# A change to a kernel

A Trainium2 kernel in raw Bass. Each change is traced through the code before it is run; then its result is given, and at the end why.

## The inputs

From the reference program:

~~~python
D_MODEL = 1024
BATCH = 1
SEQ = 512
DEPTH = 2
CHUNK = 64
Q_BLOCK = 128
EPS = 1e-6
NEG_INF = -1e30
MLA_HEADS = 8
QK_NOPE = 64
QK_ROPE = 32
V_HEAD = 64
Q_LORA = 256
KV_LORA = 128
ROPE_THETA = 10000.0
MLA_WIDTH = MLA_HEADS * V_HEAD
POOL_WINDOWS = (2, 4, 8, 16)
POOL_GROUPS = 4
POOL_GROUP_DIM = 64
POOL_WIDTH = POOL_GROUPS * POOL_GROUP_DIM
POOL_MAX_WIN = 16
SGU_BLOCK = 128
SGU_GROUPS = 4
SGU_GROUP_DIM = 64
SGU_WIDTH = SGU_GROUPS * SGU_GROUP_DIM
CONV_K = 3
CONV_WIDTH = 256
N_BRANCH = 4
D_FF = ((8 * D_MODEL + 3 * 256 - 1) // (3 * 256)) * 256
IN_SIZES = (Q_LORA, KV_LORA, QK_ROPE, POOL_WIDTH, SGU_WIDTH, SGU_WIDTH,
            CONV_WIDTH, CONV_WIDTH, CONV_WIDTH, N_BRANCH * D_MODEL)
IN_WIDTH = sum(IN_SIZES)
DEPTH_2 = 1
GRID_W = 64
CTX_LEN = 256
NA_HEADS = 8
NA_HEAD_DIM = 64
NA_WIN_ROWS = 8
NA_WIN_COLS = 16
GLA_HEADS = 4
GLA_DK = 64
GLA_DV = 128
GLA_GATE_RANK = 16
GLA_GATE_TAU = 16.0
GLA_LOG_ALPHA_MIN = -1.0
GLA_CHUNK = 64
N_MOD = 6
def setup_inputs(seed=0):
    out = dict(first_inputs(seed))
    for name, value in second_inputs(seed + 1).items():
        if name != "x":
            out[name + "_2"] = value
    return out
def setup_inputs(seed=0):
    import zlib
    import numpy as np
    out = dict(_drawn_inputs(seed))
    spreads = {}
    factors = {'g_cq': 7.263,
     'g_ckv': 4.575,
     'ctx_2': 5.787,
     'c_ctx_2': 3.493,
     'b_mod_2': 6.276,
     'norm1_g_2': 8.0,
     'norm2_g_2': 8.0,
     'na_q_norm_g_2': 8.0,
     'na_k_norm_g_2': 8.0,
     'na_rpb_2': 8.0,
     'gla_w_alpha_2': 6.223,
     'gla_b_alpha_2': 4.224,
     'gla_norm_g_2': 8.0,
     'w_branch_na_2': 2.981}
    for name, (base, spread) in spreads.items():
        noise = np.random.default_rng([zlib.crc32(name.encode()), seed]).standard_normal(out[name].shape)
        drawn = base * np.exp(spread * noise) if base else spread * noise
        out[name] = __import__('jax').numpy.asarray(drawn.astype(out[name].dtype))
    for name, factor in factors.items():
        out[name] = (out[name] * factor).astype(out[name].dtype)
    return out
~~~

## The kernel

This version passes the check below. Parts that the changes do not touch are left out, as marked.

~~~python
import numpy as np
import concourse.bass as bass
from concourse import mybir
from contextlib import ExitStack
F32 = mybir.dt.float32
F32R = mybir.dt.float32r
ALU = mybir.AluOpType
ACT = mybir.ActivationFunctionType
AXX = mybir.AxisListType.X
P, S, D, KT, TT = 128, 512, 1024, 8, 4
DEPTH, HEADS, FT, CTX = 2, 8, 22, 256
EPS = 1e-6
SCALE_MLA = (64 + 32) ** -0.5
BL = 140
B_CQ, B_KR, B_PIN, B_SU, B_SV, B_CVC, B_CVX, B_CVB = 0, 3, 5, 7, 9, 11, 13, 15
B_UQN, B_UQR, B_UKV, B_HEAD, B_BRA, B_OUT, B_FFN, B_DOWN = 17, 18, 19, 20, 52, 64, 72, 116
# ... lines 17 to 59 left out
S_GLA, S_NAQ, S_NAK, S_BA, S_WA, N_SECOND = 1426, 1427, 1428, 1429, 1433, 1433 + 512
M_SHIFT1, M_GATE1, M_SHIFT2, M_SHIFT1C = (0, 0), (0, 8), (0, 16), (0, 24)
M_SCALE1, M_SCALE2, M_GATE2, M_SCALE1C = (1, 0), (1, 8), (1, 16), (1, 24)
G_PRE_MIX, G_CQ, G_CKV, POOL_SCALE, G_SGU, CONV_W, G_POST_MIX, G_PRE_FFN, G_POST_FFN = 0, 8, 10, 11, 13, 15, 21, 29, 37
W_POOL, W_SGU, B_SGU, N_PARAM = 45, 45 + 256, 45 + 256 + 512, 45 + 256 + 512 + 256
C_IDENT, C_ONES, C_ROPE, C_INV, C_WIN, C_EPS, C_MASKQ, C_MASKK, N_CONST = 0, 128, 256, 768, 800, 802, 803, 931, 1059
class Count:
    def __init__(self, sem):
        self.sem, self.base, self.n, self.outer = sem, 0, 0, []
    def inc(self, ins):
        ins.then_inc(self.sem, 1)
        self.n += 1
    def value(self):
        return self.base + self.n
# ... lines 74 to 76 left out
    def leave(self, rounds):
        base, n, per = self.outer.pop()
        assert self.n == per, (self.sem, self.n, per)
        self.base, self.n = base, n + per * rounds
def build(nc, io):
    NB = io["weights"].shape[0]
    ctx = ExitStack()
    with ctx:
# ... lines 85 to 93 left out
        resid = keep("resid", [P, KT, S])
        act_hi_at, act_lo_at = top[0], top[0] + KT * S * 4
        act_hi, act_lo = keep("act_hi", [P, KT, S], F32R), keep("act_lo", [P, KT, S], F32R)
        w_raw = keep("w_raw", [P, 2, 1024])
        w_hi, w_lo = keep("w_hi", [P, 2, 1024], F32R), keep("w_lo", [P, 2, 1024], F32R)
        tmp = keep("tmp", [P, 4, S])
# ... lines 100 to 149 left out
        mrg_hi, mrg_lo = at("mrg_hi", [P, KT, S], phase, F32R), merge("mrg_lo", [P, KT, S], F32R)
        rows, rows_pos = region(phase)
        f_hi = at("f_hi", [P, FT, S], rows_pos[0], F32R)
        f_lo = at("f_lo", [P, FT, S], rows_pos[0] + FT * S * 4, F32R)
        y = at("y", [P, KT, S], act_hi_at)
# ... lines 155 to 165 stand in the diff
        ctx_tok = at("ctx_tok", [P, 2, D], second_at - 8 * KB)
        assert second_at - 8 * KB >= phase + 96 * KB and second_at >= phase + 105 * KB, (second_at - phase) / KB
        def lay(name, shape, kb, dt=F32):
            return at(name, shape, phase + kb * KB, dt)
        k_na, v_na = lay("k_na", [P, 4, 768], 0), lay("v_na", [P, 6, S], 12)
# ... lines 171 to 184 left out
        bias = lay("bias", [P, 2, 16, 64], 48)
# ... lines 186 to 198 left out
        ident, ones = const[:, C_IDENT:C_IDENT + P], const[:, C_ONES:C_ONES + P]
        rope = const[:, C_ROPE:C_ROPE + S]
        inv16 = const[:, C_INV:C_INV + 32].rearrange("p (c t) -> p c t", c=2)
        eps = const[:, C_EPS:C_EPS + 1]
# ... lines 203 to 205 left out
        def col(start, j):
            return params[:, start + j:start + j + 1]
        bank = [ctx.enter_context(nc.psum_tensor(f"bank{i}", [P, 512], F32)) for i in range(8)]
        def sem(name):
            return ctx.enter_context(nc.semaphore(name))
        const_loaded, params_loaded, x_loaded = sem("const_loaded"), sem("params_loaded"), sem("x_loaded")
        raw_loaded = [sem("raw_loaded0"), sem("raw_loaded1")]
        hi_split, blocks_split, blocks_done = sem("hi_split"), sem("blocks_split"), sem("blocks_done")
        bank_free = [sem(f"bank_free{b}") for b in range(8)]
        x_turned, x_ready = sem("x_turned"), sem("x_ready")
        y_sq, y_sum, ss_done, root_done, spread_done, bc_done = (sem(n) for n in (
            "y_sq", "y_sum", "ss_done", "root_done", "spread_done", "bc_done"))
        x_sq, x_summed, x_root = sem("x_sq"), sem("x_summed"), sem("x_root")
        t_ready, hi_ready, lo_ready = sem("t_ready"), sem("hi_ready"), sem("lo_ready")
        cq_ss, cq_root, cq_spread, cq_bc, cqn_t, cqn_hi, cqn_lo = (sem(n) for n in (
            "cq_ss", "cq_root", "cq_spread", "cq_bc", "cqn_t", "cqn_hi", "cqn_lo"))
        pooled_ready, sv_root, vn_ready, conv_ready, small_done, sgu_ready, br_hi_ready, br_lo_ready, q_rope_ready, \
            k_rope_ready = (sem(n) for n in (
                "pooled_ready", "sv_root", "vn_ready", "conv_ready", "small_done", "sgu_ready", "br_hi_ready",
                "br_lo_ready", "q_rope_ready", "k_rope_ready"))
        staged, scored, negmax_ready, prob_ready, prob_turned, prob_t_ready, pv_done, acc_ready = (sem(n) for n in (
# ... lines 227 to 233 stand in the diff
        mod_loaded = [sem("mod_loaded0"), sem("mod_loaded1")]
        ctx_loaded, second_loaded, part_done = sem("ctx_loaded"), sem("second_loaded"), sem("part_done")
        ctx_ss, ctx_root, ctx_t, ctx_hi, ctx_lo = (sem(n) for n in ("ctx_ss", "ctx_root", "ctx_t", "ctx_hi", "ctx_lo"))
        neg_ready, exp_ready, ln_ready, totals_ready, decay_ready, exps_ready, exp_step, exps_done, kend_ready, \
            qk_ready = (sem(n) for n in (
                "neg_ready", "exp_ready", "ln_ready", "totals_ready", "decay_ready", "exps_ready", "exp_step",
                "exps_done", "kend_ready", "qk_ready"))
        k_rope_2, q_rope_2, k_root, k_spread, q_root, o_root, o_spread, att_ready, y_t, y_hi_ready, y_lo_ready = (
            sem(n) for n in ("k_rope_2", "q_rope_2", "k_root", "k_spread", "q_root", "o_root", "o_spread", "att_ready",
                             "y_t", "y_hi_ready", "y_lo_ready"))
        bias_loaded = [sem("bias_loaded0"), sem("bias_loaded1")]
        na_staged, na_scored, na_negmax, na_prob_ready, na_turned, na_prob_t_ready, na_pv, bias_used = (
            sem(n) for n in ("na_staged", "na_scored", "na_negmax", "na_prob_ready", "na_turned", "na_prob_t_ready",
                             "na_pv", "bias_used"))
        k_squares = sem("k_squares")
        def ready(eng, name):
            if name in BLOCK_OF:
                eng.wait_ge(blocks_done, BLOCK_OF[name])
# ... lines 252 to 257 left out
        def use(stage, b, k, l):
            return BANK_USES[b] * l + FIRST_USE[stage][b] + k
# ... lines 260 to 285 left out
        def _(pool):
            def split(b, j):
# ... lines 288 to 290 left out
                nc.gpsimd.tensor_tensor(w_lo[:, j, :], w_raw[:, j, :], w_hi[:, j, :].bitcast(F32),
                                        ALU.subtract).then_inc(blocks_split, 1)
# ... lines 293 to 298 left out
            with pool.Fori(1, NB // 2) as i:
                for j in range(2):
                    pool.wait_ge(raw_loaded[j], 16 * i + 16)
                    pool.wait_ge(blocks_done, 2 * i + j - 1)
                    split(2 * i + j, j)
            for b in range(NB // 2 * 2, NB):
                pool.wait_ge(raw_loaded[b % 2], 16 * (b // 2 + 1))
                pool.wait_ge(blocks_done, b - 1)
                split(b, b % 2)
        @block.tensor
        def _(pe):
            mm = nc.tensor.matmul
            def product(out, slot, tile, a_hi, a_lo, start, stop):
                w = slice(tile * P, tile * P + P)
                mm(out, w_hi[:, slot, w], a_hi, start=start, stop=False)
                mm(out, w_hi[:, slot, w], a_lo, start=False, stop=False)
                return mm(out, w_lo[:, slot, w], a_hi, start=False, stop=stop)
            def product_tok(out, slot, cols, a_hi, a_lo, start, stop):
                mm(out, a_hi, w_hi[:, slot, cols], start=start, stop=False)
                mm(out, a_lo, w_hi[:, slot, cols], start=False, stop=False)
                return mm(out, a_hi, w_lo[:, slot, cols], start=False, stop=stop)
# ... lines 320 to 323 left out
            def y_norm_sums(n):
                pe.wait_ge(y_sum, 8 * n + 8 + 2)
                for tt in range(TT):
                    last = mm(bank[7][:, tt:tt + 1], sum_sq[:, tt * P:tt * P + P], ones[:, 0:1], start=True, stop=True)
                last.then_inc(ss_done, 1)
            def y_norm_spread(n):
                pe.wait_ge(spread_done, n + 1)
# ... lines 331 to 340 stand in the diff
                mm(out, w_hi[:, slot, tile * P:tile * P + P], rows_hi, start=start, stop=False)
                mm(out, w_hi[:, slot, tile * P:tile * P + P], rows_lo, start=False, stop=False)
            def low_part(out, slot, tile, rows_hi, stop):
                return mm(out, w_lo[:, slot, tile * P:tile * P + P], rows_hi, start=False, stop=stop)
            def block_product(b, out, slot, rows_hi, rows_lo, ks, start=True, stop=True):
                pe.wait_ge(hi_split, b + 1)
                for t, k in enumerate(ks):
                    high_parts(out, slot, t, rows_hi[:, k, :], rows_lo[:, k, :], start and t == 0)
                take(b)
                for t, k in enumerate(ks):
                    last = low_part(out, slot, t, rows_hi[:, k, :], stop and k == ks[-1])
                last.then_inc(blocks_done, 1)
            def full(b, out, slot):
                block_product(b, out, slot, act_hi, act_lo, range(KT))
            def half_full(b, out, slot, half):
                if half == 0:
                    pe.wait_ge(hi_split, b + 1)
                    for k in range(KT):
                        mm(out, w_hi[:, slot, k * P:k * P + P], act_hi[:, k, :], start=(k == 0), stop=False)
                    for k in range(4):
                        mm(out, w_hi[:, slot, k * P:k * P + P], act_lo[:, k, :], start=False, stop=False)
                else:
                    for k in range(4, KT):
                        mm(out, w_hi[:, slot, k * P:k * P + P], act_lo[:, k, :], start=False, stop=False)
                    take(b)
# ... lines 366 to 372 stand in the diff
                for k in range(KT):
                    pe.wait_ge(lo_ready, lo0 + k + 1)
# ... lines 375 to 391 stand in the diff
                with pe.Fori(0, 2) as i:
                    for m in range(4):
                        free(m, down_ordinal(m) + i)
                        for part in range(3):
                            pe.wait_ge(f_lo_ready, f0 + 2 + (16 if part < 2 else FT))
                            block_product(b0 + 2 * FT + 12 * i + 3 * m + part, bank[m][:, :], (3 * m + part + odd) % 2,
                                          f_hi, f_lo, range(8 * part, min(8 * part + 8, FT)), part == 0, part == 2)
            def merging(l, b_bra, which, at, odd=0):
# ... lines 400 to 406 left out
                with pe.Fori(0, 2) as i:
                    for pr in range(2):
                        b0 = b_bra + 6 * i + 3 * pr
# ... lines 410 to 420 left out
                        last.then_inc(blocks_done, 1)
            def w_out(l, b_out, which, at, odd=0):
# ... lines 423 to 433 left out
                for last in lasts:
                    last.then_inc(blocks_done, 1)
# ... lines 436 to 440 left out
            for k in range(KT):
                if k >= 4:
                    pe.wait_ge(x_ready, k - 3)
# ... lines 444 to 447 left out
            pe.wait_ge(x_ready, KT)
            x_norm_sums(0)
            with pe.Fori(0, DEPTH) as l:
# ... lines 451 to 456 left out
                for half in range(2):
# ... lines 458 to 461 left out
                    last.then_inc(blocks_done, 1)
                for u in range(4, 8):
                    full(BL * l + B_PIN + u - 4, early_bank(u)[:, :], (B_PIN + u - 4) % 2)
                    if u == 5:
                        for v in range(3):
                            pe.wait_ge(bank_free[v], use("early", v, 0, l) + 2)
# ... lines 468 to 475 left out
                for half in range(2):
# ... lines 477 to 484 left out
                    last.then_inc(blocks_done, 1)
# ... lines 486 to 493 left out
                for part, b in ((0, B_UQN), (1, B_UQR)):
# ... lines 495 to 499 left out
                    last.then_inc(blocks_done, 1)
# ... lines 501 to 508 left out
                last.then_inc(blocks_done, 1)
# ... lines 510 to 525 left out
                with pe.Fori(0, HEADS // 2) as i:
                    for s in range(2):
                        h = 8 * l + 2 * i + s
                        b0 = BL * l + B_HEAD + 8 * i + 4 * s
# ... lines 530 to 550 left out
                        take(b0 + 3)
# ... lines 552 to 556 left out
                        last.then_inc(blocks_done, 1)
# ... lines 558 to 560 left out
                            for kt in range(qt + 1):
                                at_t = (kt * TT - kt * (kt - 1) // 2 + qt - kt) * P
                                last = mm(bank[3][:, qt * 64:qt * 64 + 64], prob_t[:, at_t:at_t + P],
                                          v_tok[:, kt, 2 * i + s, :], start=(kt == 0), stop=(kt == qt))
                        last.then_inc(pv_done, 1)
                merging(l, BL * l + B_BRA, use, merge_1)
# ... lines 567 to 574 stand in the diff
                        last = mm(bank[5][:, j:j + 1], mod_acc[:, j, :], ones[:, 0:1], start=True, stop=True)
                    return last
                pe.wait_ge(mod_summed, 32 * l + 32)
                mod_sums(0, 6)
                y_norm_spread(2 * l + 1)
                mod_sums(6, 2)
                x_norm_sums(2 * l + 2, lambda k: mod_sums(8 + 2 * k, 2) if k < KT - 1 else None)
# ... lines 582 to 587 left out
            def context(name_c, slot, lo=False):
# ... lines 589 to 593 left out
                last.then_inc(blocks_done, 1)
# ... lines 595 to 602 left out
            def values(rel, name):
                for part_ in range(4):
# ... lines 605 to 615 left out
                    last.then_inc(blocks_done, 1)
# ... lines 617 to 771 left out
            with pe.Fori(0, 2) as i:
                for pr in range(2):
                    b0 = B2_NA + 6 * i + 3 * pr
                    slot = (B2_NA + 3 * pr) % 2
                    for s in range(2):
# ... lines 777 to 827 left out
                        else:
                            gla_branch(1, 0, use_2("na", 0, 4 * i + 2 * pr + 1, 0)).then_inc(blocks_done, 1)
# ... lines 830 to 838 left out
            for b in range(4):
                pe.wait_ge(bank_free[b], use_2("down", b, 0, 0) + 3)
# ... lines 841 to 848 left out
        def _(act):
            run = nc.scalar.activation
            def evacuated(u, l):
                act.wait_ge(bank_free[u % 4], use("early", u % 4, u // 4, l) + 2)
            def rows_out(n, b0, per):
                with act.Fori(0, 2) as i:
                    for m in range(4):
                        act.wait_ge(blocks_done, b0 + per * (4 * i + m + 1))
                        act.wait_ge(y_sum, 8 * n + 4 * i + m + 1)
                        run(squares[m % 2], bank[m][:, :], ACT.Square).then_inc(y_sq, 1)
                        run(y[:, 4 * i + m, :], bank[m][:, :], ACT.Copy).then_inc(bank_free[m], 1)
            def y_norm(n):
                act.wait_ge(ss_done, n + 1)
                run(root[:, 0:4], bank[7][:, 0:4], ACT.Sqrt, bias=eps, scale=1.0 / D).then_inc(root_done, 1)
            def x_squares(n, updated):
                for k in range(KT):
                    updated(k)
                    act.wait_ge(x_summed, 8 * n + k + 1)
# ... lines 867 to 873 stand in the diff
                    run(act_hi[:, k, :], tmp[:, k % 4, :], ACT.Copy).then_inc(hi_ready, 1)
            def ffn(b0, ordinal, f0):
                with act.Fori(0, FT // 2) as i:
                    for j in range(2):
# ... lines 878 to 883 stand in the diff
                for f in range(4):
                    act.wait_ge(turned, 4 * l + f + 1)
                    run(at_hi[:, f, :], bank[f][:, :], ACT.Copy).then_inc(turn_hi, 1)
                with act.Fori(0, 2) as i:
                    for pr in range(2):
                        b0 = b_bra + 6 * i + 3 * pr
                        for j in range(2):
                            act.wait_ge(blocks_done, b0 + j + 1)
                            act.wait_ge(bank_free[2 + j], which("bra", 2 + j, 2 * i + pr, l) + 1)
                            run(gates[:, j, :], bank[j][:, :], ACT.Sigmoid).then_inc(bank_free[j], 1)
                        for j in range(2):
                            m = 4 * i + 2 * pr + j
                            act.wait_ge(mrg_ready, 8 * l + m + 1)
                            run(m_hi[:, m, :], tmp[:, 2 + j, :], ACT.Copy).then_inc(mrg_hi_ready, 1)
# ... lines 898 to 900 left out
            act.wait_ge(const_loaded, 16)
            act.wait_ge(cs_loaded, 16)
            run(cs[:, :, :], cs[:, :, :], ACT.Silu).then_inc(cs_ready, 1)
            x_squares(0, lambda k: act.wait_ge(x_ready, k + 1))
            x_norm(0)
            with act.Fori(0, DEPTH) as l:
                act.wait_ge(x_ready, 16 * l + 8)
                act.dma_start(params[:, :], io["params"][l]).then_inc(params_loaded, 16)
                apply_hi(2 * l)
                for u in range(3):
                    act.wait_ge(blocks_done, BL * l + B_CQ + u + 1)
                    run(cq_raw[:, u, :], bank[u][:, :], ACT.Copy)
                    run(tmp[:, u, :], bank[u][:, :], ACT.Square).then_inc(bank_free[u], 1)
                for u in (4, 5):
                    act.wait_ge(blocks_done, BL * l + B_PIN + u - 3)
                    run(pin[:, u - 4, 16:], bank[u % 4][:, :], ACT.Copy).then_inc(bank_free[u % 4], 1)
                act.wait_ge(cq_ss, l + 1)
                run(root_c[:, 0:4], bank[7][:, 0:4], ACT.Sqrt, bias=eps, scale=1.0 / 256)
                run(root_c[:, 4:8], bank[7][:, 4:8], ACT.Sqrt, bias=eps, scale=1.0 / 128).then_inc(cq_root, 1)
                for u in (6, 7):
                    act.wait_ge(blocks_done, BL * l + B_PIN + u - 3)
                    run(s_u[:, u - 6, :], bank[u % 4][:, :], ACT.Copy).then_inc(bank_free[u % 4], 1)
                act.wait_ge(blocks_done, BL * l + B_SV + 2)
                for tt in range(TT):
                    run(cv_b[:, tt // 2, tt % 2 * 256:tt % 2 * 256 + 256], bank[tt][:, 0:256], ACT.Square, accum_out=ss_v[:, tt:tt + 1])
                    run(s_v[:, tt, :], bank[tt][:, 0:256], ACT.Copy).then_inc(bank_free[tt], 1)
                for u in range(8, 12):
                    evacuated(u, l)
                run(root_v[:, :], ss_v[:, :], ACT.Sqrt, bias=eps, scale=1.0 / 256).then_inc(sv_root, 1)
                for j in range(3):
                    act.wait_ge(cqn_t, 3 * l + j + 1)
                    run(br_hi[:, j, :], cq_raw[:, j, :], ACT.Copy).then_inc(cqn_hi, 1)
                for u, dst in ((12, cv_c), (13, cv_c), (16, cv_b), (17, cv_b)):
                    act.wait_ge(blocks_done, BL * l + B_CVC + u - 11)
                    run(dst[:, u % 2, :], bank[u % 4][:, :], ACT.Copy).then_inc(bank_free[u % 4], 1)
                act.wait_ge(blocks_done, BL * l + B_UQN + 1)
                for m in range(4):
                    u = 18 + m
                    run(q_nope[:, m, :], bank[u % 4][:, :], ACT.Copy).then_inc(bank_free[u % 4], 1)
                act.wait_ge(k_nope_done, l + 1)
                for m in range(4):
                    u = 26 + m
                    run(k_nope[:, m, :], bank[u % 4][:, :], ACT.Copy).then_inc(bank_free[u % 4], 1)
                act.wait_ge(blocks_done, BL * l + B_UKV + 1)
# ... lines 945 to 948 left out
                for j in range(2):
                    act.wait_ge(conv_ready, 2 * l + j + 1)
                    run(br_hi[:, 4 + j, :], tmp[:, j, :], ACT.Copy).then_inc(br_hi_ready, 1)
                for c in range(2):
# ... lines 953 to 957 left out
                    run(br_hi[:, c, :], tmp[:, 2 + c, :], ACT.Copy).then_inc(br_hi_ready, 1)
                for c in range(2):
                    act.wait_ge(sgu_ready, 4 * l + 2 * c + 2)
                    run(br_hi[:, 2 + c, :], s_u[:, c, :], ACT.Copy).then_inc(br_hi_ready, 1)
                with act.Fori(0, HEADS // 2) as i:
                    for s in range(2):
                        h = 8 * l + 2 * i + s
                        b0 = BL * l + B_HEAD + 8 * i + 4 * s
                        def sigmoid(j):
                            act.wait_ge(blocks_done, b0 + j + 1)
# ... lines 968 to 972 left out
                        for qt in range(TT):
                            keys, at_p = (qt + 1) * P, qt * (qt + 1) // 2 * P
                            act.wait_ge(negmax_ready, 4 * h + qt + 1)
                            run(prob[:, at_p:at_p + keys], bank[4 + qt][:, 0:keys], ACT.Exp,
                                bias=negmax[:, qt:qt + 1], scale=SCALE_MLA,
                                accum_out=rowsum[:, qt:qt + 1]).then_inc(prob_ready, 1)
                        sigmoid(1)
                        sigmoid(2)
                        for kt, at_t in ((1, 512), (2, 896)):
                            act.wait_ge(prob_turned, 4 * h + kt + 1)
                            run(prob_t[:, at_t:at_t + (TT - kt) * P], bank[4 + kt][:, 0:(TT - kt) * P],
                                ACT.Copy).then_inc(prob_t_ready, 1)
# ... lines 985 to 994 stand in the diff
                x_norm(2 * l + 2)
            def out_of(name, dst, func=ACT.Copy, cols=S, part=slice(0, P), at_col=0, **kw):
                run(dst, bank[BANK_OF[name]][part, at_col:at_col + cols], func, **kw).then_inc(bank_free[BANK_OF[name]], 1)
            for j in range(4):
                ready(act, f"ctx{j}")
                run(ctx_sq[:, 2 * j:2 * j + 2, :].rearrange("p k t -> p (k t)"), bank[BANK_OF[f"ctx{j}"]][:, :],
                    ACT.Square)
                out_of(f"ctx{j}", ctx_n[:, 2 * j:2 * j + 2, :].rearrange("p k t -> p (k t)"))
            act.wait_ge(ctx_ss, 1)
            run(root_row_c[:, :], bank[6][:, 0:CTX], ACT.Sqrt, bias=eps, scale=1.0 / D).then_inc(ctx_root, 1)
            def apply_hi_mod(a, shift):
                for k in range(KT):
                    act.wait_ge(t_ready, 8 * a + k + 1)
                    run(act_hi[:, k, :], tmp[:, k % 4, :], ACT.Identity, bias=mod(shift, k)).then_inc(hi_ready, 1)
            apply_hi_mod(2 * DEPTH, M_SHIFT1)
            for k in range(KT):
                act.wait_ge(ctx_t, k + 1)
                run(hc_hi[:, k, :], ctx_n[:, k, :], ACT.Identity, bias=mod(M_SHIFT1C, k)).then_inc(ctx_hi, 1)
            ready(act, "lr")
            out_of("lr", z_lr[0:32, 0:S], part=slice(0, 32))
            out_of("lr_c", z_lr[0:32, S:S + CTX], cols=CTX, part=slice(0, 32))
            for m in range(2):
                ready(act, f"kgc{m}")
                out_of(f"kgc{m}", k_gc[:, m, :], cols=CTX)
            for c in range(4):
                ready(act, f"z{c}")
                out_of(f"z{c}", la[:, c, 0:S], ACT.Identity, bias=sec(S_BA + c))
            for j in range(2):
                ready(act, f"zc{j}")
                run(la[:, 2 * j, S:S + CTX], bank[BANK_OF[f"zc{j}"]][:, 0:CTX], ACT.Identity, bias=sec(S_BA + 2 * j))
                out_of(f"zc{j}", la[:, 2 * j + 1, S:S + CTX], ACT.Identity, cols=CTX, at_col=CTX,
                       bias=sec(S_BA + 2 * j + 1))
# ... lines 1027 to 1029 left out
            run(la[:, :, :], la[:, :, :], ACT.Ln, bias=ones[:, 0:1]).then_inc(ln_ready, 1)
# ... lines 1031 to 1049 left out
            for j, c in enumerate((0, 2, 1, 3)):
                start, end = (cum, la) if c < 2 else (la, cum)
                act.wait_ge(exps_ready, j + 1)
                run(k_inv[:, c, :], start[:, c, 0:S], ACT.Exp, scale=-1.0).then_inc(exp_step, 1)
# ... lines 1054 to 1083 left out
            act.dma_start(bias[:, 0, :, :].rearrange("p u k -> p (u k)"), io["bias"][0]).then_inc(bias_loaded[0], 16)
            for h in range(4):
                act.wait_ge(y_t, h + 1)
                run(y_hi[:, h, :], o_gla[:, h, :], ACT.Copy).then_inc(y_hi_ready, 1)
            with act.Fori(0, 2) as i:
                for pr in range(2):
                    b0 = B2_NA + 6 * i + 3 * pr
                    for s in range(2):
# ... lines 1092 to 1099 left out
                        def turned_out(qt):
# ... lines 1101 to 1104 left out
                            run(na_prob_t[:, qt % 2, 4:6, :].rearrange("p t k -> p (t k)"),
                                bank[5 + 2 * (qt % 2)][:, 0:CTX], ACT.Copy).then_inc(na_prob_t_ready, 1)
                        softmax(0)
                        softmax(1)
                        if s == 1:
                            act.wait_ge(blocks_done, b0 + 2)
# ... lines 1111 to 1113 left out
                        if s == 0:
                            act.wait_ge(blocks_done, b0 + 1)
# ... lines 1116 to 1118 left out
                        softmax(2)
                        softmax(3)
                        turned_out(2)
                        turned_out(3)
            act.wait_ge(bias_loaded[0], 16 * 5)
            merging(DEPTH, B2_BRA, use_2, merge_2)
            x_squares(2 * DEPTH + 1, lambda k: act.wait_ge(bank_free[k % 4], use_2("out", k % 4, k // 4, 0) + 2))
            x_norm(2 * DEPTH + 1)
            apply_hi_mod(2 * DEPTH + 1, M_SHIFT2)
            ffn(B2_FFN, lambda b: use_2("ffn", b, 0, 0), FT * DEPTH)
            act.wait_ge(out_ready, 8)
            act.dma_start(io["out"].rearrange("(t p) d -> p t d", p=P), x_tok[:, :, :]).then_inc(stored, 16)
            act.wait_ge(stored, 16)
        @block.vector
        def _(dve):
            step = Count(dve_step)
            v = nc.vector
            def did(ins):
                step.inc(ins)
                dve.wait_ge(step.sem, step.value())
            def y_squares(n, each=None):
                step.inc(v.memset(sum_sq, 0.0))
                cleared = step.value()
                with dve.Fori(0, 2) as i:
                    if each is not None:
                        step.enter(i, MOD_STEPS)
                    for m in range(4):
                        if each is not None:
                            each(i, m)
                        dve.wait_ge(step.sem, cleared)
                        dve.wait_ge(y_sq, 8 * n + 4 * i + m + 1)
                        dve.wait_ge(y_sum, 8 * n + 4 * i + m + 2)
                        v.tensor_tensor(sum_sq, sum_sq, squares[m % 2], ALU.add).then_inc(y_sum, 1)
                    if each is not None:
                        step.leave(2)
            def y_norm(n):
                dve.wait_ge(root_done, n + 1)
                did(v.reciprocal(rroot[:, 0:4], root[:, 0:4]))
# ... lines 1157 to 1165 stand in the diff
                    v.tensor_tensor(act_lo[:, k, :], tmp[:, k % 4, :], act_hi[:, k, :].bitcast(F32), ALU.subtract)\
                        .then_inc(lo_ready, 1)
# ... lines 1168 to 1185 stand in the diff
                        dve.wait_ge(blocks_done, b0 + 4 * i + 2 * j + 2)
                        dve.wait_ge(bank_free[2 * j], ordinal(2 * j) + i + 2)
                        dve.wait_ge(f_lo_ready, f0 + 2 * i + j + 1)
                        v.tensor_tensor(tmp[:, 2 + j, :], tmp[:, j, :], bank[2 * j + 1][:, :], ALU.mult)\
                            .then_inc(bank_free[2 * j + 1], 1)
                        dve.wait_ge(f_hi_ready, f0 + 2 * i + j + 1)
                        v.tensor_tensor(f_lo[:, 2 * i + j, :], tmp[:, 2 + j, :], f_hi[:, 2 * i + j, :].bitcast(F32),
                                        ALU.subtract).then_inc(f_lo_ready, 1)
            def merging(l, b_bra, which, at):
                at_hi, at_lo, gates, sums, m_hi, m_lo, _ = at
                for f in range(4):
                    dve.wait_ge(turn_hi, 4 * l + f + 1)
                    v.tensor_tensor(at_lo[:, f, :], bank[f][:, :], at_hi[:, f, :].bitcast(F32), ALU.subtract)\
                        .then_inc(bank_free[f], 1)
                with dve.Fori(0, 2) as i:
                    for pr in range(2):
                        b0 = b_bra + 6 * i + 3 * pr
                        for j in range(2):
                            m = 4 * i + 2 * pr + j
                            n = which("bra", 2 + j, 2 * i + pr, l)
                            dve.wait_ge(blocks_done, b0 + 3)
# ... lines 1207 to 1213 left out
                        for j in range(2):
                            m = 4 * i + 2 * pr + j
                            dve.wait_ge(mrg_hi_ready, 8 * l + m + 1)
                            v.tensor_tensor(m_lo[:, m, :], tmp[:, 2 + j, :], m_hi[:, m, :].bitcast(F32),
                                            ALU.subtract).then_inc(mrg_lo_ready, 1)
            def modulation(l, i, m):
                prod = tmp[:, 0:2, :].rearrange("p a (b c) -> p (a b) c", c=P)
                summed = 32 * l + 16 * i + 4 * m
                for g in range(3):
# ... lines 1223 to 1225 left out
                    for who in range(2 if g == 0 else 1):
                        ins = v.tensor_tensor(prod, raw, cs[:, who, :].unsqueeze(2).to_broadcast([P, KT, P]), ALU.mult)
# ... lines 1228 to 1239 left out
            for j in range(2):
                v.memset(credit[:, 16 + j:17 + j], 0.0).then_inc(y_sum, 1)
                v.memset(credit[:, 18 + j:19 + j], 0.0).then_inc(x_summed, 1)
# ... lines 1243 to 1246 left out
            for j in range(2):
                v.memset(negmax[:, j:j + 1], 0.0).then_inc(f_lo_ready, 1)
                v.memset(rinv[:, j:j + 1], 0.0).then_inc(mrg_lo_ready, 1)
            for k in range(KT):
                dve.wait_ge(x_turned, k + 1)
                v.tensor_copy(resid[:, k, :], bank[4 + k % 4][:, :]).then_inc(x_ready, 1)
            dve.wait_ge(x_ready, 8)
            dve.wait_ge(cs_ready, 1)
            x_norm(0)
            with dve.Fori(0, DEPTH) as l:
                step.enter(l, PER_LAYER)
                dve.wait_ge(x_ready, 16 * l + 8)
                def evacuated(u):
                    dve.wait_ge(bank_free[u % 4], use("early", u % 4, u // 4, l) + 2)
# ... lines 1261 to 1265 left out
                dve.wait_ge(blocks_done, BL * l + B_KR + 2)
# ... lines 1267 to 1319 left out
                dve.wait_ge(blocks_done, BL * l + B_UQR + 1)
# ... lines 1321 to 1351 left out
                with dve.Fori(0, HEADS // 2) as i:
# ... lines 1353 to 1356 left out
                    for s in range(2):
                        h = 8 * l + 2 * i + s
                        b0 = BL * l + B_HEAD + 8 * i + 4 * s
# ... lines 1360 to 1370 left out
                        dve.wait_ge(bank_free[3], use("head", 3, 2 * i + s, l) + 1)
# ... lines 1372 to 1376 left out
                        dve.wait_ge(blocks_done, b0 + 4)
# ... lines 1378 to 1394 left out
                            .then_inc(bank_free[3], 1)
                    step.leave(HEADS // 2)
                merging(l, BL * l + B_BRA, use, merge_1)
                dve.wait_ge(mrg_lo_ready, 8 * l + 8 + 2)
                y_squares(2 * l)
# ... lines 1400 to 1409 stand in the diff
                    dve.wait_ge(bank_free[m], use("down", m, 0, l) + 3)
                y_norm(2 * l + 1)
                add_rows(G_POST_FFN, 16 * l + 16)
                x_norm(2 * l + 2)
                dve.wait_ge(mods_done, l + 1)
                v.tensor_copy(mod_sb[:, l, :], bank[5][:, 0:32]).then_inc(mod_ready, 1)
                step.leave(DEPTH)
            def out_of(name, dst, other, op=ALU.mult):
                v.tensor_tensor(dst, bank[BANK_OF[name]][:, :], other, op).then_inc(bank_free[BANK_OF[name]], 1)
            dve.wait_ge(x_ready, 16 * DEPTH + 8)
            dve.wait_ge(mod_ready, DEPTH)
# ... lines 1421 to 1426 left out
            def apply_mod(a, gain, shift):
                def low(k):
                    dve.wait_ge(hi_ready, 8 * a + k + 1)
                    v.scalar_tensor_tensor(act_lo[:, k, :], tmp[:, k % 4, :], mod(shift, k),
                                           act_hi[:, k, :].bitcast(F32), ALU.add, ALU.subtract).then_inc(lo_ready, 1)
# ... lines 1432 to 1438 stand in the diff
                low(KT - 1)
            apply_mod(2 * DEPTH, gain1, M_SHIFT1)
            dve.wait_ge(ctx_root, 1)
            did(v.reciprocal(rstd_row_c[:, :], root_row_c[:, :]))
            for k in range(KT):
                v.scalar_tensor_tensor(ctx_n[:, k, :], ctx_n[:, k, :], gain1_c[:, k:k + 1], rstd_row_c[:, :],
                                       ALU.mult, ALU.mult).then_inc(ctx_t, 1)
            for k in range(KT):
                dve.wait_ge(ctx_hi, k + 1)
                v.scalar_tensor_tensor(hc_lo[:, k, :], ctx_n[:, k, :], mod(M_SHIFT1C, k),
                                       hc_hi[:, k, :].bitcast(F32), ALU.add, ALU.subtract).then_inc(ctx_lo, 1)
            def rope_2(name, name_s, dst, signal):
# ... lines 1451 to 1456 left out
                for m in range(2):
                    read_out(dve, f"{name}{m}")
                    read_out(dve, f"{name_s}{m}")
                    v.tensor_tensor(dst[:, m, :], dst[:, m, :], tmp[:, m, :], ALU.add).then_inc(signal, 1)
            dve.wait_ge(lo_ready, 8 * (2 * DEPTH + 1))
# ... lines 1462 to 1517 left out
            for p in range(2):
                if p == 1:
                    ready(dve, "o1")
                for d in range(2):
# ... lines 1522 to 1527 left out
                    for n in order:
# ... lines 1529 to 1532 left out
                        ins = v.scalar_tensor_tensor(
# ... lines 1534 to 1577 left out
            for h in range(4):
                dve.wait_ge(y_hi_ready, h + 1)
                ins = v.tensor_tensor(y_lo[:, h, :], o_gla[:, h, :], y_hi[:, h, :].bitcast(F32), ALU.subtract)
# ... lines 1581 to 1583 left out
            with dve.Fori(0, 2) as i:
                step.enter(i, NA_STEPS)
                for pr in range(2):
                    b0 = B2_NA + 6 * i + 3 * pr
# ... lines 1588 to 1592 left out
                    for s in range(2):
# ... lines 1594 to 1597 left out
                        for qt in range(TT):
                            prob, scale = na_prob[:, qt % 2, :], q_scale_st[:, s, qt:qt + 1]
                            dve.wait_ge(na_scored, 4 * h + qt + 1)
                            dve.wait_ge(na_turned, 4 * h + qt + 1)
                            ins = v.scalar_tensor_tensor(
# ... lines 1603 to 1760 left out
def constants():
# ... lines 1762 to 1769 left out
    for g, w in enumerate((2, 4, 8, 16)):
        rows = slice(64 * (g % 2), 64 * (g % 2) + 64)
# ... lines 1772 to 1801 left out
~~~

## The check

Each version is built for the chip and then run in the instruction-level simulator with its race detector on. The run must end, and the outputs must be finite and agree with the reference within bounds. A version can fail by a data race, a semaphore race, a deadlock, NaN or inf, wrong values, a read of memory that it has not written, or a refusal by the build. The simulator fills memory that was never written with NaN and refuses most reads of bytes that still belong to an earlier tile.

## Change 1, to the kernel above

~~~diff
--- before.py
+++ after.py
@@ -155,11 +155,11 @@
         mod_acc = at("mod_acc", [P, 32, P], act_lo_at)
         high, _ = region(rows_pos[0] + 2 * FT * S * 4)
         mod_raw = high("mod_raw", [P, 2, 1024])
-        root_row, rstd_row = rows("root_row", [P, S]), rows("rstd_row", [P, S])
         root_row_c, rstd_row_c = rows("root_row_c", [P, CTX]), rows("rstd_row_c", [P, CTX])
         x_tok = rows("x_tok", [P, TT, D])
         squares = [spread[:, 4 * j:4 * j + 4, :].rearrange("p j c -> p (j c)") for j in range(2)]
         sum_sq = tmp[:, 2, :]
+        rstd_row, root_row = squares
         KB = 1024
         second_at = (nc.sbuf_usable_end - N_SECOND * 4) // 64 * 64
         second = at("second", [P, N_SECOND], second_at)
@@ -227,7 +227,7 @@
             "staged", "scored", "negmax_ready", "prob_ready", "prob_turned", "prob_t_ready", "pv_done", "acc_ready"))
         turned, turn_hi, mrg_ready, mrg_hi_ready, mrg_lo_ready = (sem(n) for n in (
             "turned", "turn_hi", "mrg_ready", "mrg_hi_ready", "mrg_lo_ready"))
-        silu_done, f_hi_ready, f_lo_ready = sem("silu_done"), sem("f_hi_ready"), sem("f_lo_ready")
+        silu_done, f_ready, f_hi_ready, f_lo_ready = (sem(n) for n in ("silu_done", "f_ready", "f_hi_ready", "f_lo_ready"))
         k_nope_done, dve_step, out_ready, stored = sem("k_nope_done"), sem("dve_step"), sem("out_ready"), sem("stored")
         cs_loaded, cs_ready, mod_used, mod_summed, mods_done, mod_ready = (sem(n) for n in (
             "cs_loaded", "cs_ready", "mod_used", "mod_summed", "mods_done", "mod_ready"))
@@ -331,10 +331,12 @@
                 for tt in range(TT):
                     last = mm(bank[6][:, tt * P:tt * P + P], spread[:, tt, :], ident, start=True, stop=True)
                 last.then_inc(bc_done, 1)
+            def x_norm_sum(n, k):
+                pe.wait_ge(x_sq, 8 * n + k + 1)
+                mm(bank[7][:, :], ones, squares[k % 2], start=(k == 0), stop=(k == KT - 1)).then_inc(x_summed, 1)
             def x_norm_sums(n, between=None):
                 for k in range(KT):
-                    pe.wait_ge(x_sq, 8 * n + k + 1)
-                    mm(bank[7][:, :], ones, squares[k % 2], start=(k == 0), stop=(k == KT - 1)).then_inc(x_summed, 1)
+                    x_norm_sum(n, k)
                     if between is not None:
                         between(k)
             def high_parts(out, slot, tile, rows_hi, rows_lo, start):
@@ -366,7 +368,7 @@
                     for k in range(KT):
                         last = low_part(out, slot, k, act_hi[:, k, :], k == KT - 1)
                     last.then_inc(blocks_done, 1)
-            def first_two(b, outs, lo0, slot, signal=True):
+            def first_two(b, outs, lo0, slot, signal=True, norm=None):
                 take(b)
                 take(b + 1)
                 lasts = [None, None]
@@ -375,17 +377,19 @@
                     for j in range(2):
                         lasts[j] = product(outs[j], (slot + j) % 2, k, act_hi[:, k, :], act_lo[:, k, :], k == 0,
                                            k == KT - 1)
+                    if norm is not None:
+                        x_norm_sum(norm, k)
                 if signal:
                     for last in lasts:
                         last.then_inc(blocks_done, 1)
-            def ffn(b0, lo0, ordinal, down_ordinal, f0, odd=0):
+            def ffn(b0, lo0, ordinal, down_ordinal, f0, odd=0, norm=None):
                 def pairs(i, js):
                     for j in js:
                         free(j, ordinal(j) + i)
                         full(b0 + 4 * i + j, bank[j][:, :], (j + odd) % 2)
                 for j in range(2):
                     free(j, ordinal(j))
-                first_two(b0, [bank[0][:, :], bank[1][:, :]], lo0, odd)
+                first_two(b0, [bank[0][:, :], bank[1][:, :]], lo0, odd, norm=norm)
                 pairs(0, (2, 3))
                 with pe.Fori(1, FT // 2) as i:
                     pairs(i, range(4))
@@ -567,8 +571,8 @@
                 w_out(l, BL * l + B_OUT, use, merge_1)
                 y_norm_sums(2 * l)
                 y_norm_spread(2 * l)
-                x_norm_sums(2 * l + 1)
-                ffn(BL * l + B_FFN, 16 * l + 8, lambda b: use("ffn", b, 0, l), lambda b: use("down", b, 0, l), FT * l)
+                ffn(BL * l + B_FFN, 16 * l + 8, lambda b: use("ffn", b, 0, l), lambda b: use("down", b, 0, l), FT * l,
+                    norm=2 * l + 1)
                 y_norm_sums(2 * l + 1)
                 def mod_sums(j0, n):
                     for j in range(j0, j0 + n):
@@ -867,7 +871,7 @@
                     run(squares[k % 2], resid[:, k, :], ACT.Square).then_inc(x_sq, 1)
             def x_norm(n):
                 act.wait_ge(x_summed, 8 * n + 8 + 2)
-                run(root_row[:, :], bank[7][:, :], ACT.Sqrt, bias=eps, scale=1.0 / D).then_inc(x_root, 1)
+                run(root_row, bank[7][:, :], ACT.Sqrt, bias=eps, scale=1.0 / D).then_inc(x_root, 1)
             def apply_hi(a):
                 for k in range(KT):
                     act.wait_ge(t_ready, 8 * a + k + 1)
@@ -878,6 +882,13 @@
                         act.wait_ge(blocks_done, b0 + 4 * i + 2 * j + 1)
                         run(tmp[:, j, :], bank[2 * j][:, :], ACT.Silu).then_inc(bank_free[2 * j], 1)
                         act.wait_ge(bank_free[2 * j + 1], ordinal(2 * j + 1) + i + 2)
+                        run(f_hi[:, 2 * i + j, :], tmp[:, 2 + j, :], ACT.Copy).then_inc(f_hi_ready, 1)
+            def ffn_scaled(b0, ordinal, f0):
+                with act.Fori(0, FT // 2) as i:
+                    for j in range(2):
+                        act.wait_ge(bank_free[2 * j], ordinal(2 * j) + i + 2)
+                        run(tmp[:, j, :], tmp[:, j, :], ACT.Silu).then_inc(silu_done, 1)
+                        act.wait_ge(f_ready, f0 + 2 * i + j + 1)
                         run(f_hi[:, 2 * i + j, :], tmp[:, 2 + j, :], ACT.Copy).then_inc(f_hi_ready, 1)
             def merging(l, b_bra, which, at):
                 at_hi, _, gates, _, m_hi, _, _ = at
@@ -985,10 +996,13 @@
                 merging(l, BL * l + B_BRA, use, merge_1)
                 rows_out(2 * l, BL * l + B_OUT, 1)
                 y_norm(2 * l)
-                x_squares(2 * l + 1, lambda k: act.wait_ge(x_ready, 16 * l + 8 + k + 1))
+                for k in range(KT):
+                    act.wait_ge(x_ready, 16 * l + 8 + k + 1)
+                    run(act_hi[:, k, :], resid[:, k, :], ACT.Copy, scale=col(G_PRE_FFN, k)).then_inc(hi_ready, 1)
+                    act.wait_ge(x_summed, 8 * (2 * l + 1) + k + 1)
+                    run(squares[k % 2], resid[:, k, :], ACT.Square).then_inc(x_sq, 1)
                 x_norm(2 * l + 1)
-                apply_hi(2 * l + 1)
-                ffn(BL * l + B_FFN, lambda b: use("ffn", b, 0, l), FT * l)
+                ffn_scaled(BL * l + B_FFN, lambda b: use("ffn", b, 0, l), FT * l)
                 rows_out(2 * l + 1, BL * l + B_DOWN, 3)
                 y_norm(2 * l + 1)
                 x_squares(2 * l + 2, lambda k: act.wait_ge(x_ready, 16 * l + 16 + k + 1))
@@ -1157,9 +1171,12 @@
                 v.tensor_copy(spread[:, 0:4, :], rroot[:, 0:4].unsqueeze(2).to_broadcast([P, 4, P]))\
                     .then_inc(spread_done, 1)
                 dve.wait_ge(bc_done, n + 1)
+            def x_norm_later(n):
+                dve.wait_ge(x_root, n + 1)
+                step.inc(v.reciprocal(rstd_row, root_row))
+                return step.value()
             def x_norm(n):
-                dve.wait_ge(x_root, n + 1)
-                did(v.reciprocal(rstd_row[:, :], root_row[:, :]))
+                dve.wait_ge(step.sem, x_norm_later(n))
             def apply(a, gains):
                 def low(k):
                     dve.wait_ge(hi_ready, 8 * a + k + 1)
@@ -1168,18 +1185,39 @@
                 for k in range(KT):
                     if k >= 4:
                         dve.wait_ge(lo_ready, 8 * a + k - 3)
-                    v.scalar_tensor_tensor(tmp[:, k % 4, :], resid[:, k, :], col(gains, k), rstd_row[:, :],
+                    v.scalar_tensor_tensor(tmp[:, k % 4, :], resid[:, k, :], col(gains, k), rstd_row,
                                            ALU.mult, ALU.mult).then_inc(t_ready, 1)
                     if k >= 1:
                         low(k - 1)
                 low(KT - 1)
-            def add_rows(gains, x0):
+            def add_rows(gains, x0, then=None):
                 for k in range(KT):
                     if k >= 4:
                         dve.wait_ge(x_ready, x0 + k - 3)
                     did(v.scalar_tensor_tensor(tmp[:, k % 4, :], y[:, k, :], col(gains, k), bank[6][:, :],
                                                ALU.mult, ALU.mult))
                     v.tensor_tensor(resid[:, k, :], resid[:, k, :], tmp[:, k % 4, :], ALU.add).then_inc(x_ready, 1)
+                    if then is not None and k >= 1:
+                        then(k - 1)
+                if then is not None:
+                    then(KT - 1)
+            def ffn_scaled(rstd_there, b0, ordinal, f0):
+                with dve.Fori(0, FT // 2) as i:
+                    for j in range(2):
+                        dve.wait_ge(blocks_done, b0 + 4 * i + 2 * j + 1)
+                        dve.wait_ge(f_lo_ready, f0 + 2 * i + j + 1)
+                        dve.wait_ge(step.sem, rstd_there)
+                        v.tensor_tensor(tmp[:, j, :], bank[2 * j][:, :], rstd_row, ALU.mult)\
+                            .then_inc(bank_free[2 * j], 1)
+                        dve.wait_ge(blocks_done, b0 + 4 * i + 2 * j + 2)
+                        v.tensor_tensor(tmp[:, 2 + j, :], bank[2 * j + 1][:, :], rstd_row, ALU.mult)\
+                            .then_inc(bank_free[2 * j + 1], 1)
+                        dve.wait_ge(bank_free[2 * j + 1], ordinal(2 * j + 1) + i + 2)
+                        dve.wait_ge(silu_done, f0 + 2 * i + j + 1)
+                        v.tensor_tensor(tmp[:, 2 + j, :], tmp[:, 2 + j, :], tmp[:, j, :], ALU.mult).then_inc(f_ready, 1)
+                        dve.wait_ge(f_hi_ready, f0 + 2 * i + j + 1)
+                        v.tensor_tensor(f_lo[:, 2 * i + j, :], tmp[:, 2 + j, :], f_hi[:, 2 * i + j, :].bitcast(F32),
+                                        ALU.subtract).then_inc(f_lo_ready, 1)
             def ffn(b0, ordinal, f0):
                 with dve.Fori(0, FT // 2) as i:
                     for j in range(2):
@@ -1400,10 +1438,13 @@
                 for m in range(4):
                     dve.wait_ge(bank_free[m], use("out", m, 0, l) + 3)
                 y_norm(2 * l)
-                add_rows(G_POST_MIX, 16 * l + 8)
-                x_norm(2 * l + 1)
-                apply(2 * l + 1, G_PRE_FFN)
-                ffn(BL * l + B_FFN, lambda b: use("ffn", b, 0, l), FT * l)
+                def rows_low(k):
+                    dve.wait_ge(hi_ready, 8 * (2 * l + 1) + k + 1)
+                    v.scalar_tensor_tensor(act_lo[:, k, :], resid[:, k, :], col(G_PRE_FFN, k),
+                                           act_hi[:, k, :].bitcast(F32), ALU.mult, ALU.subtract).then_inc(lo_ready, 1)
+                add_rows(G_POST_MIX, 16 * l + 8, rows_low)
+                rstd_there = x_norm_later(2 * l + 1)
+                ffn_scaled(rstd_there, BL * l + B_FFN, lambda b: use("ffn", b, 0, l), FT * l)
                 dve.wait_ge(f_lo_ready, FT * l + FT + 2)
                 y_squares(2 * l + 1, lambda i, m: modulation(l, i, m))
                 for m in range(4):
@@ -1432,7 +1473,7 @@
                 for k in range(KT):
                     if k >= 4:
                         dve.wait_ge(lo_ready, 8 * a + k - 3)
-                    v.scalar_tensor_tensor(tmp[:, k % 4, :], resid[:, k, :], gain[:, k:k + 1], rstd_row[:, :],
+                    v.scalar_tensor_tensor(tmp[:, k % 4, :], resid[:, k, :], gain[:, k:k + 1], rstd_row,
                                            ALU.mult, ALU.mult).then_inc(t_ready, 1)
                     if k >= 1:
                         low(k - 1)
~~~

### Trace

**1. Diff hunks in order.**
- Buffers: `root_row` and `rstd_row` leave the `rows` region and become `squares[1]` and `squares[0]`, both inside `spread`. `root_row_c`, `rstd_row_c` and `x_tok` move down 4 KiB.
- Semaphores: `f_ready` is new.
- PE: `x_norm_sum` is split out. `first_two` and `ffn` take `norm`, which puts the bank 7 sums between the products into banks 0 and 1. The layer body drops `x_norm_sums(2 * l + 1)`.
- ACT: new `ffn_scaled`. The layer replaces `x_squares`, `apply_hi(2 * l + 1)` and `ffn` with a loop writing `act_hi` and squares, then `ffn_scaled`.
- DVE: `x_norm_later`, `add_rows(..., then)` and `ffn_scaled` are new. The layer drops `apply(2 * l + 1, G_PRE_FFN)` and adds `rows_low`.
- `apply` and `apply_mod` only change how `rstd_row` is written.

**2. Does `root_row`/`rstd_row` over `squares` collide with the sums?** ACT writes `root_row` after `act.wait_ge(x_summed, 8 * n + 8 + 2)`. With the two credits from the start, that means all 8 sums of norm n are complete. DVE writes `rstd_row` into `squares[0]` only after `x_root`. The next writer of `squares[0]` in the layer is `rows_out(2 * l + 1, ...)`, which waits for a down block; part 2 of that block needs `f_lo_ready` at f0 + 2 + 22. The last read of `rstd_row` precedes the last `f_lo` on DVE through a chain of waits. This aliasing is ordered.

**3. `y` lies on `act_hi`. Does the early `act_hi` write destroy unread `y`?** ACT writes `act_hi[:, k, :]` after `x_ready` 16l+8+k+1. DVE increments that after `did(...)` has completed the read of `y[:, k, :]`. For k=0 only row 0 is overwritten, while DVE goes on to row 1. The slices are disjoint, so this holds for k=7 too.

**4. Can the interleaved sums stall in layer 0 (n=1)?** `x_summed` stands at 2+8=10.
- ACT k=0 waits 9 and k=1 waits 10; both pass. k=2 waits 11, so sum 0 must be done.
- PE sum 0 follows product 0, which needs `lo_ready` 9. `rows_low(0)` needs `hi_ready` 9, and ACT issued that hi at k=0.
- At k=7, ACT needs sum 5. PE product 5 needs `rows_low(5)`, which needs hi 5, and ACT wrote that two trips earlier.

No cycle appears. Bank 7 is separate from banks 0 and 1, so their accumulation groups do not share a zero region.

**5. The new operands.** `run(act_hi[:, k, :], resid[:, k, :], ACT.Copy, scale=col(G_PRE_FFN, k))` uses a `[P, 1]` scale, which the Trainium skill's ScalarE page allows as a per-partition pointer. Each scaling multiply in DVE's `ffn_scaled` has one PSUM and one SBUF input. The algebra holds, because the reciprocal root is per token (the free axis) and factors out of the products.

**6. `ffn_scaled` buffers.** For element e = 2i+j, DVE waits `f_lo_ready` ≥ f0+e+1. With two credits, elements up to e-2 are finished, so `tmp[:, j, :]` and `tmp[:, 2 + j, :]` are free. At e=0 and e=1 the credits cover it; at e=21 elements up to 19 are done. ACT's Silu waits on `bank_free[2 * j]`, which DVE now increments once per trip, so the count is unchanged. `silu_done`, `f_ready` and `f_hi_ready` each gain 22 per layer, matching `f0 = FT * l`.

**7. The `step` count.** `x_norm_later` performs one `step.inc`, as `did` did before, so `PER_LAYER` still agrees. `rstd_there` is taken inside layer l and waited on before the first multiply.

**8. Semaphores of the removed blocks.** The removed `apply(2 * l + 1, ...)` incremented `t_ready` 8 times and `lo_ready` 8 times. The removed `apply_hi(2 * l + 1)` waited on `t_ready` and incremented `hi_ready` 8 times. In the new code:
- `hi_ready`: the ACT loop's `act_hi` write carries `.then_inc(hi_ready, 1)`, 8 times. Kept.
- `lo_ready`: `rows_low` ends in `.then_inc(lo_ready, 1)`, 8 times. Kept.
- `t_ready`: neither the ACT loop, `rows_low` nor `add_rows` increments it. `add_rows` gives only `step` and `x_ready`.

Do the remaining `t_ready` waits account for the missing 8? `apply_hi(a)` is still `act.wait_ge(t_ready, 8 * a + k + 1)`, and the layer calls `apply_hi(2 * l)`. `apply_hi_mod` waits on the same formula.

**9. Running `t_ready` by hand.**
- Layer 0, a=0: DVE's `apply` raises `t_ready` from 0 to 8; ACT waits 1 to 8. Passes.
- Layer 0, middle (a=1): previously 8 to 16, now it stays 8. `hi_ready` and `lo_ready` reach 16.
- Layer 1, a=2: ACT's first wait is `t_ready` ≥ 17. DVE issues k=0 (`t_ready` 9) and k=1 (`t_ready` 10), then `low(0)` waits `hi_ready` ≥ 8·2+0+1 = 17 while it stands at 16.

ACT needs `t_ready` 17 while DVE stops at 10. DVE needs `hi_ready` 17, which only ACT can give.

**10. Could an unprinted line supply the 8 increments?** In the passing code the a-based formula used exactly 8 per application: a=0 and 1 in layer 0, a=2 and 3 in layer 1, then 4 and 5. `apply` and `apply_mod` supplied these. The diff adds no other increment. A hidden surplus of 8 would have let the old waits pass before their `tmp` rows were written. The call of `apply(2 * l, ...)` is itself unprinted, but its `hi_ready`/`t_ready` pairing is fixed by the printed helper. Nothing closes the gap.

**11. Remaining places.** The moved `root_row_c` and `rstd_row_c` occupy phase+0 to +2 KiB, under `k_na`. The hidden layout lines leave their other neighbours unseen, and execution does not get that far. `params` reads on ACT follow layer 0's `t_ready` chain.

**12. Weighing.** Layer 0 is expected to run cleanly: the aliasing, bank 7 sums and new feed-forward handshakes are ordered. On entry to layer 1, ACT and DVE should block each other on every schedule, because `t_ready` lags by 8. PE then starves for `lo_ready`, and nothing downstream can complete. The forecast is a deadlock.

Verdict before the run: it deadlocks (chance of passing: 3 in 100).

### Result

The version deadlocked.

~~~text
DeadlockException: Deadlock detected!
simulate(): machine quiescent with 21 timeline(s) still parked — deadlock:
  core 0 I-10066: parked on SemWait { wait: SyncWait { sync_type: semaphore, id: 106, ant_name: Some("blocks_split"), wait_mode: sem_ge_reg, wait_value: None, wait_reg: Some("SP_tmp_176") }, receive_overhead_ns: 0 }
  core 0 I-304: parked on SemWait { wait: SyncWait { sync_type: semaphore, id: 107, ant_name: Some("blocks_done"), wait_mode: sem_ge_reg, wait_value: None, wait_reg: Some("Pool_tmp_301") }, receive_overhead_ns: 35 }
  core 0 I-404: parked on SemWait { wait: SyncWait { sync_type: semaphore, id: 129, ant_name: Some("lo_ready"), wait_mode: sem_ge_reg, wait_value: None, wait_reg: Some("PE_tmp_401") }, receive_overhead_ns: 29 }
  core 0 I-6205: parked on SemWait { wait: SyncWait { sync_type: semaphore, id: 127, ant_name: Some("t_ready"), wait_mode: sem_ge_reg, wait_value: None, wait_reg: Some("Activation_tmp_6202") }, receive_overhead_ns: 8 }
[cut]
~~~

## Trying a fix

Steps 8 and 9 found it: the message parks Activation I-6205 on `t_ready` and PE I-404 on `lo_ready`. This repair numbers the remaining `t_ready` groups consecutively; both later `apply_hi_mod` calls have the same slip, so the three calls change.

~~~diff
--- before.py
+++ after.py
@@ -918,5 +918,5 @@
                 act.wait_ge(x_ready, 16 * l + 8)
                 act.dma_start(params[:, :], io["params"][l]).then_inc(params_loaded, 16)
-                apply_hi(2 * l)
+                apply_hi(l)
                 for u in range(3):
                     act.wait_ge(blocks_done, BL * l + B_CQ + u + 1)
@@ -1021,5 +1021,5 @@
                     act.wait_ge(t_ready, 8 * a + k + 1)
                     run(act_hi[:, k, :], tmp[:, k % 4, :], ACT.Identity, bias=mod(shift, k)).then_inc(hi_ready, 1)
-            apply_hi_mod(2 * DEPTH, M_SHIFT1)
+            apply_hi_mod(DEPTH, M_SHIFT1)
             for k in range(KT):
                 act.wait_ge(ctx_t, k + 1)
@@ -1139,5 +1139,5 @@
             x_squares(2 * DEPTH + 1, lambda k: act.wait_ge(bank_free[k % 4], use_2("out", k % 4, k // 4, 0) + 2))
             x_norm(2 * DEPTH + 1)
-            apply_hi_mod(2 * DEPTH + 1, M_SHIFT2)
+            apply_hi_mod(DEPTH + 1, M_SHIFT2)
             ffn(B2_FFN, lambda b: use_2("ffn", b, 0, 0), FT * DEPTH)
             act.wait_ge(out_ready, 8)
~~~

The groups of eight `t_ready` increments now meet bases 0, 8, 16 and 24. In both ACT helpers `a` only sets that wait, so `hi_ready` and `lo_ready` keep their six groups and the DVE arguments stay. The remaining risk is a `t_ready` wait on a left-out line, or a race or layout conflict in layer 1 or the second part, which the deadlock hid. The printed handshakes look ordered, so a pass is expected. Chance of passing: 88 in 100.

The patched version passed the check.

The run confirms that three renumbered calls end the deadlock and that the layout, interleaved sums and handshakes pass together; no part was run alone, and the patched version was not run on a chip. The patch cures the fault: each wait again needs the increments of its own group, so ACT still stays behind DVE's writes of `tmp`. It gives up nothing of the change and adds no order. Layer 1's call had asked for 8 increments too many, and each of the two later calls for 16. Renumbering is not the only possible repair: eight more `t_ready` increments from DVE in each middle pass would also meet the old thresholds (not run).

## Why change 1 failed

The rule comes from the code's counts: a wait for at least a count must not ask for more than the increments that can precede it. Before the change, every index `a` had its own eight increments from DVE's `apply` or `apply_mod`, so the threshold `8 * a + k + 1` met the total exactly.

A chip would hang too: the Trainium skill's page on debugging hangs names unsatisfiable semaphore waits as a cause (not run).

The trace in hindsight. The forecast was right, and steps 8 and 9 decided it; their numbers recount correctly. Step 10 rested on the unprinted DVE call `apply(2 * l, ...)`, inferred from the printed helper; the parked `t_ready` wait and the pass after renumbering support it. Step 11 left the neighbours of `root_row_c` and `rstd_row_c` open. The patched version keeps the new layout, the `squares` aliasing, the interleaved bank 7 sums and `ffn_scaled`, and the check accepts them together.

To carry over. When a change adds or removes increments of a shared, never-cleared semaphore, recount every later wait on it, above all those whose threshold is computed from a call index such as `8 * a + k + 1`, including those in the next loop trip and after the loop.
